# A change to a kernel

A Trainium2 kernel in Tile. Each change is traced through the code before it is run; then its result is given, and at the end why.

## The inputs

From the reference program:

~~~python
D_MODEL = 2048
BATCH = 1
SEQ = 256
DEPTH = 2
HEAD_DIM = 128
N_HEADS_NA = 6
N_HEADS_DIL = 6
N_HEADS_MEM = 4
W_NA = N_HEADS_NA * HEAD_DIM
W_DIL = N_HEADS_DIL * HEAD_DIM
W_MEM = N_HEADS_MEM * HEAD_DIM
MIX_WIDTH = W_NA + W_DIL + W_MEM
IN_SPLITS = (W_NA,) * 4 + (W_DIL,) * 4 + (W_MEM,) * 2
IN_COLS = sum(IN_SPLITS)
N_MEM = 256
GRID_W = 64
NA_WIN_ROWS = 8
NA_WIN_COLS = 16
NA_QCOL_BLOCK = 16
NA_KCOL_BLOCK = 32
DIL_CONFIGS = ((128, 1), (512, 4), (2048, 16))
ROPE_THETA = 10000.0
EPS = 1e-6
NEG = -1e30
SCALE = HEAD_DIM ** -0.5
DEPTH_2 = 1
CHUNK = 64
Q_BLOCK = 128
SSM_WIDTH = 1024
SSM_GROUP = 16
SSM_GROUPS = SSM_WIDTH // SSM_GROUP
SSM_STATE = 64
ATTN_WIDTH = 1024
N_HEADS = 8
HEAD_DIM_2 = ATTN_WIDTH // N_HEADS // 2
V_DIM = 2 * HEAD_DIM_2
IN_WIDTH = SSM_WIDTH + 3 * ATTN_WIDTH + 2 * D_MODEL
_FF_RAW = -(-8 * D_MODEL // 3)
D_FF = -(-_FF_RAW // 256) * 256
N_BUCKETS = 32
MAX_DISTANCE = 128
RMS_EPS = 1e-6
SUBLN_EPS = 1e-5
_drawn_inputs = setup_inputs
def setup_inputs(seed=0):
    out = dict(first_inputs(seed))
    for name, value in second_inputs(seed + 1).items():
        if name != "x":
            out[name + "_2"] = value
    return out
def setup_inputs(seed=0):
    import zlib
    import numpy as np
    out = dict(_drawn_inputs(seed))
    spreads = {}
    factors = {'norm_g': 8.0,
     'na_rpb': 8.0,
     'mem_norm_g': 8.0,
     'norm1_w_2': 3.316,
     'lam_re_2': 64.0,
     'lam_im_2': 40.84,
     'log_step_2': 41.456,
     'ssm_b_re_2': 57.08,
     'ssm_b_im_2': 56.408,
     'ssm_c_re_2': 57.84,
     'ssm_c_im_2': 57.168,
     'b_glu_2': 31.977,
     'q_norm_w_2': 6.792,
     'k_norm_w_2': 6.297,
     'lambda_q1_2': 52.485,
     'lambda_k1_2': 22.852,
     'subln_w_2': 7.052,
     'norm2_w_2': 4.179,
     'lambda_q2_2': 8.0,
     'lambda_k2_2': 8.0}
    for name, (base, spread) in spreads.items():
        noise = np.random.default_rng([zlib.crc32(name.encode()), seed]).standard_normal(out[name].shape)
        drawn = base * np.exp(spread * noise) if base else spread * noise
        out[name] = __import__('jax').numpy.asarray(drawn.astype(out[name].dtype))
    for name, factor in factors.items():
        out[name] = (out[name] * factor).astype(out[name].dtype)
    return out
~~~

## The kernel

This version passes the check below. Parts that the changes do not touch are left out, as marked.

~~~python
import math
from collections import deque
from contextlib import ExitStack
import numpy as np
import concourse.bass as bass
import concourse.tile as tile
from concourse import mybir
from concourse.masks import make_identity
F32 = mybir.dt.float32
F32R = mybir.dt.float32r
AF = mybir.ActivationFunctionType
ALU = mybir.AluOpType
AX = mybir.AxisListType
PSUM = bass.MemoryType.PSUM
DRAM = bass.MemoryType.DRAM
T = 256
D = 2048
EPS = 1e-6
# ... lines 19 to 24 left out
GELU_C = math.sqrt(2.0 / math.pi)
# ... lines 26 to 28 left out
AHEAD = 3
WBUFS = 5
HALVES = ((0, 6), (6, 11))
# ... lines 32 to 50 stand in the diff
            self.step()
class Split:
    def __init__(self, pool, n, tag):
        self.hi = [pool.tile([128, 4, T], F32R, tag=f"{tag}h{i}", name=f"{tag}h{i}") for i in range(n)]
        self.lo = [pool.tile([128, 4, T], F32R, tag=f"{tag}l{i}", name=f"{tag}l{i}") for i in range(n)]
        self.ready = [0] * n
    def fresh(self):
        self.ready = [0] * len(self.ready)
class Stream:
    def __init__(self, nc, plan, wpool, spool):
        self.nc, self.wpool, self.spool = nc, wpool, spool
        self.src = [(w, j) for w in plan for j in range(w.shape[0])]
        self.loaded = deque()
        self.nload = 0
        self.nsplit = 0
        self.pieces = {}
    def load(self, upto):
        while self.nload < min(upto, len(self.src)):
            src, j = self.src[self.nload]
            w = self.wpool.tile([128, 2, 512], F32, tag="w", name="w")
            self.nc.sync.dma_start(out=w, in_=src[j])
            self.loaded.append(w)
            self.nload += 1
    def split(self, upto):
        nc = self.nc
        while self.nsplit < min(upto, len(self.src)):
            self.load(self.nsplit + WBUFS)
            w = self.loaded.popleft()
            hi = self.spool.tile([128, 2, 512], F32R, tag="whi", name="whi")
            lo = self.spool.tile([128, 2, 512], F32R, tag="wlo", name="wlo")
            nc.scalar.copy(hi, w)
# ... lines 82 to 84 left out
def build(tc, nc, A, out, upto=99):
    ctx = ExitStack()
    with ctx:
        ctx.enter_context(tc.manual_schedule())
        _build(ctx, tc, nc, A, out, upto)
def _build(ctx, tc, nc, A, out, upto):
    pool = lambda name, bufs=1, **k: ctx.enter_context(tc.tile_pool(name=name, bufs=bufs, **k))
# ... lines 92 to 97 left out
    stg_p = pool("stg", 4)
    head_p = pool("head", 2)
    sm_p = pool("small", 6)
    bias_p = pool("bias", 2)
    scratch = pool("scratch", 1, space=DRAM)
    bg = Bg(2)
# ... lines 104 to 110 stand in the diff
    VMG = vec[:, 32:48]
    VN1 = vec[:, 48:64]
    VN2 = vec[:, 64:80]
    wqk = const.tile([128, 1], F32, name="wqk")
    nc.vector.tensor_tensor(out=wqk, in0=vec[:, 80:81], in1=vec[:, 81:82], op=ALU.mult)
    nc.vector.tensor_scalar(out=wqk, in0=wqk, scalar1=0.125, scalar2=None, op0=ALU.mult)
    sub8 = const.tile([128, 1], F32, name="sub8")
    nc.vector.tensor_scalar(out=sub8, in0=vec[:, 82:83], scalar1=0.8, scalar2=None, op0=ALU.mult)
    plan = [A["w_mem"][l, c] for l in range(2) for c in range(2)]
    for l in range(2):
        plan += [A["w_in1"][l, c] for c in range(14)]
        plan += [A["w_out1"][l, c] for c in range(4)]
    w2, wp, wa = A["w_in2"], A["w_ps"], A["w_pa"]
    plan += [w2[c] for c in range(10)] + [A["w_glu"][c] for c in range(2)] + [wp[0], wa[0]]
    for j in range(1, 4):
        plan += [w2[8 + 2 * j], w2[9 + 2 * j], wp[j], wa[j]]
    plan += [A["w_out2"][c] for c in range(4)]
    for a, b in HALVES:
        for c in range(a, b):
            plan += [A["w_gate"][c], A["w_up"][c]]
        plan += [A["w_down"][c, 2 * a:2 * b] for c in range(4)]
    st = Stream(nc, plan, wpool, spool)
    pos = [0]
    def att(shape):
        p = att_ps.tile([128, 512], F32, tag="att", name="att")
        n = int(np.prod(shape))
        names = " ".join("abc"[: len(shape)])
        if len(shape) == 1:
            return p[:, 0:n]
        return p[:, 0:n].rearrange(f"p ({names}) -> p {names}", **dict(zip("abc", shape)))
    def linear(src, evac, nk=None):
        ng = nk or len(src.hi)
        ps = lin_ps.tile([128, 2, 512], F32, tag="lin", name="lin")
        nkt = 4 * ng
        for kt in range(nkt):
            g = kt // 4
            if kt % 4 == 0:
                bg.until(lambda: src.ready[g] >= 4)
            i = pos[0] // 2
            st.split(i + 1 + AHEAD)
            hi, lo = st.pieces[i]
            j = pos[0] % 2
            for th in range(2):
                xh = src.hi[g][:, kt % 4, th * 128:(th + 1) * 128]
                xl = src.lo[g][:, kt % 4, th * 128:(th + 1) * 128]
                o = ps[:, th, :]
                nc.tensor.matmul(o, xh, hi[:, j, :], start=(kt == 0), stop=False)
                nc.tensor.matmul(o, xh, lo[:, j, :], start=False, stop=False)
                nc.tensor.matmul(o, xl, hi[:, j, :], start=False, stop=(kt == nkt - 1))
            pos[0] += 1
            if j == 1:
                del st.pieces[i]
            if kt == nkt - 1:
                evac(ps)
            bg.step()
    def to_split(src, dst, kts, scale):
        ps = att([2, 256])
# ... lines 168 to 180 left out
        else:
            for k in range(2):
                s = scale[:, kts + k:kts + k + 1]
                nc.scalar.activation(hi[:, k, :], ps[:, k, :], AF.Copy, scale=s)
                nc.vector.scalar_tensor_tensor(out=lo[:, k, :], in0=ps[:, k, :], scalar=s, in1=hi[:, k, :].bitcast(F32), op0=ALU.mult, op1=ALU.subtract)
        dst.ready[g] += 2
# ... lines 187 to 189 left out
    def sumsq(src, ss, c):
        for th in range(2):
            junk = head_p.tile([128, 512], F32, tag="junk", name="junk")
            nc.scalar.activation(junk, src[:, th, :], AF.Square, accum_out=ss[:, th, c:c + 1])
    def prep(src, c, dst, scale, ss):
        if ss is not None:
            sumsq(src, ss, c)
            yield
        for h in range(2):
            yield from to_split(blocks(src, 2 * h), dst, 4 * c + 2 * h, scale)
    def rstd_of(ss, rs, n, eps):
        m = sm_p.tile([128, 2], F32, tag="ms", name="ms")
        nc.vector.reduce_sum(out=m, in_=ss, axis=AX.X)
        nc.vector.tensor_scalar(out=m, in0=m, scalar1=1.0 / n, scalar2=eps, op0=ALU.mult, op1=ALU.add)
        nc.gpsimd.tensor_tensor(out=rs, in0=m, in1=mhalf[:, 0:2], op=ALU.pow)
    x = [res.tile([128, 2, 512], F32, name=f"x{c}") for c in range(4)]
    hT = Split(res, 4, "hT")
    ss = res.tile([128, 2, 4], F32, name="ss")
    rs = res.tile([128, 2], F32, name="rs")
    rsh = res.tile([128, 2], F32, name="rsh")
    rsf = res.tile([128, 2], F32, name="rsf")
    ssf = res.tile([128, 2, 4], F32, name="ssf")
    a4 = res.tile([128, 2, 2, 32], F32, name="a4")
    def rstd_task(ss, eps=EPS):
        rstd_of(ss, rs, D, eps)
        nc.gpsimd.tensor_scalar(out=rsh, in0=rs, scalar1=0.5, scalar2=None, op0=ALU.mult)
    b1 = ExitStack()
    p1 = b1.enter_context(tc.tile_pool(name="b1", bufs=1))
    yT = Split(p1, 4, "yT")
    mkT = [p1.tile([128, 4, 256], F32, name=f"mkT{l}") for l in range(2)]
# ... lines 220 to 240 stand in the diff
        nc.vector.tensor_tensor(out=x[c][:, 1, :], in0=x[c][:, 1, :], in1=fg, op=ALU.mult)
        yield
        yield from prep(x[c], c, hT, VN1, ss)
        if c == 3:
            rstd_of(ssf, rsf, D, EPS)
            m = sm_p.tile([128, 2], F32, tag="ms", name="ms1")
            nc.vector.reduce_sum(out=m, in_=ss, axis=AX.X)
            nc.vector.tensor_tensor(out=m, in0=m, in1=rsf, op=ALU.mult)
            nc.vector.tensor_tensor(out=m, in0=m, in1=rsf, op=ALU.mult)
            nc.vector.tensor_scalar(out=m, in0=m, scalar1=1.0 / D, scalar2=EPS, op0=ALU.mult, op1=ALU.add)
            nc.gpsimd.tensor_tensor(out=rs, in0=m, in1=mhalf[:, 0:2], op=ALU.pow)
            nc.gpsimd.tensor_tensor(out=rs, in0=rs, in1=rsf, op=ALU.mult)
# ... lines 253 to 265 stand in the diff
    def mk_task(l, t):
        for h in range(0, 4, 2):
            ps = att([2, 256])
            for k in range(2):
                for th in range(2):
                    nc.tensor.transpose(ps[:, k, th * 128:(th + 1) * 128], t[:, th, (h + k) * 128:(h + k + 1) * 128], idn)
            yield
            nc.scalar.copy(mkT[l][:, h:h + 2, :], ps)
# ... lines 274 to 282 stand in the diff
            t = stage()
            scaled(t, ps, rsm)
            bg.add(mk_task(l, t))
# ... lines 286 to 305 stand in the diff
            nc.tensor.transpose(ps[:, 0, th * 128:(th + 1) * 128], qs[:, th, :], idn)
        if kT is None:
            for th in range(2):
                nc.tensor.transpose(ps[:, 1, th * 128:(th + 1) * 128], ks[:, th, :], idn)
        yield
        if kT is None:
            nc.scalar.activation(qk, ps, AF.Copy, scale=SCALE ** 0.5)
            kT = qk[:, 1, :]
        else:
            nc.scalar.activation(qk[:, 0, :], ps[:, 0, :], AF.Copy, scale=SCALE)
        yield
        ps = att([2, 256])
        for th in range(2):
            nc.tensor.matmul(ps[:, th, :], qk[:, 0, th * 128:(th + 1) * 128], kT, start=True, stop=True)
        yield
        s = head_p.tile([128, 2, 256], F32, tag="s", name="s")
        mx = sm_p.tile([128, 2], F32, tag="mx", name="mx")
        sm = sm_p.tile([128, 2], F32, tag="sm", name="sm")
        if b is not None:
            for th in range(2):
                nc.vector.tensor_tensor_reduce(
                    out=s[:, th, :], in0=ps[:, th, :], in1=b[:, th, :], scale=-1.0, scalar=3e38,
                    op0=ALU.add, op1=ALU.min, accum_out=mx[:, th:th + 1])
            for th in range(2):
                nc.scalar.activation(s[:, th, :], s[:, th, :], AF.Exp, bias=mx[:, th:th + 1], scale=-1.0, accum_out=sm[:, th:th + 1])
        else:
            nc.vector.tensor_reduce(out=mx, in_=ps, axis=AX.X, op=ALU.max, negate=True)
            for th in range(2):
                nc.scalar.activation(s[:, th, :], ps[:, th, :], AF.Exp, bias=mx[:, th:th + 1], scale=1.0, accum_out=sm[:, th:th + 1])
        yield
        yield
        ps = att([2, 256])
        for kt in range(2):
            for th in range(2):
                nc.tensor.transpose(ps[:, kt, th * 128:(th + 1) * 128], s[:, th, kt * 128:(kt + 1) * 128], idn)
# ... lines 341 to 345 left out
        ps = att([2, 128])
        for th in range(2):
# ... lines 348 to 355 left out
        for th in range(2):
            tt = t[:, th, 0:w].rearrange("p (u d) -> p u d", d=64)
            t1 = head_p.tile([128, 512], F32, tag="junk", name="rt1")
            t2 = head_p.tile([128, 512], F32, tag="rt", name="rt2")
# ... lines 360 to 369 left out
    for l in range(2):
        S = {}
        O = {}
        def ev_stage(key, nrope=0):
            def ev(ps):
                t = stage()
                S[key] = [t, 0]
                scaled(t, ps, rs)
                if nrope:
                    bg.add(rope(t, nrope))
# ... lines 380 to 406 left out
        def ev_gate(g, kg):
            def ev(ps):
                bg.until(lambda: not glive[0])
                glive[0] = 1
                gt = g_p.tile([128, 2, 512], F32, tag="gt", name="gt")
                for th in range(2):
                    nc.scalar.activation(gt[:, th, :], ps[:, th, :], AF.Tanh, scale=rsh[:, th:th + 1])
                for th in range(2):
                    nc.vector.scalar_tensor_tensor(out=gt[:, th, :], in0=gt[:, th, :], scalar=1.0, in1=ps[:, th, :], op0=ALU.add, op1=ALU.mult)
                bg.add(gate_task(g, kg, gt))
# ... lines 417 to 427 left out
        for g in range(3):
            nr = [HEADS1[4 * g][0] == "dl", HEADS1[4 * g + 2][0] == "dl"]
            linear(hT, ev_stage(f"A{g}", 4 * nr[0]))
            def ev_b(ps):
                ev_stage(f"B{g}", 2 * nr[1])(ps)
                new_o(g)
                S[f"A{g}"].append(2)
                S[f"B{g}"].append(3)
                for i in range(2):
                    a = unit(f"A{g}", 2 * i), unit(f"A{g}", 2 * i + 1), unit(f"B{g}", 2 + i)
                    bias = A["nab"][l, HEADS1[4 * g + i][1]] if HEADS1[4 * g + i][0] == "na" else A["dlb"]
                    bg.add(attend(*a, O[g][0][:, :, i * 128:(i + 1) * 128], bias, None,
                                  lambda g=g: (use(f"A{g}", f"B{g}")(), cnt(g))))
            def ev_c(ps):
                ev_stage(f"C{g}", 2 * nr[1])(ps)
                S[f"C{g}"].append(2)
                for i in range(2, 4):
                    kq = f"B{g}" if i == 2 else f"C{g}"
                    a = unit(kq, 0), unit(kq, 1), unit(f"C{g}", i)
                    bias = A["nab"][l, HEADS1[4 * g + i][1]] if HEADS1[4 * g + i][0] == "na" else A["dlb"]
                    keys = ("B", "C") if i == 2 else ("C",)
                    bg.add(attend(*a, O[g][0][:, :, i * 128:(i + 1) * 128], bias, None,
                                  lambda g=g, keys=keys: (use(*[k + str(g) for k in keys])(), cnt(g))))
            linear(hT, ev_b)
            linear(hT, ev_c)
            linear(hT, ev_gate(*((("M", 0), (0, 1), (1, 2))[g])))
        linear(hT, ev_gate(2, 3))
        hT.fresh()
        def ev_out(c):
            def ev(ps):
                nc.vector.tensor_add(x[c], x[c], ps)
                if l == 0:
                    bg.add(prep(x[c], c, hT, VNG[1], ss))
                    if c == 3:
                        bg.add(iter_task(lambda: rstd_task(ss)))
                else:
                    bg.add(between(c))
            return ev
# ... lines 466 to 472 stand in the diff
            nc.sync.dma_start(out=out[:, :, c * 512:(c + 1) * 512], in_=x[c])
        return
    right = ExitStack()
    oy_p = right.enter_context(tc.tile_pool(name="oy", bufs=1, side="right"))
    OA = [oy_p.tile([128, 2, 512], F32, name=f"oa{g}") for g in range(2)]
    UY = [oy_p.tile([128, 512], F32, name=f"uy{q}") for q in range(4)]
    lamv = oy_p.tile([128, 4, 64], F32, name="lamv")
    nlam = res.tile([128, 1], F32, name="nlam")
    left = ExitStack()
    ssm_p = left.enter_context(tc.tile_pool(name="ssm", bufs=1))
# ... lines 483 to 489 stand in the diff
            j = head_p.tile([128, 64], F32, tag="junk", name="lj")
            nc.vector.tensor_tensor(out=j, in0=lamv[:, 2 * i, :], in1=lamv[:, 2 * i + 1, :], op=ALU.mult)
            nc.vector.reduce_sum(out=e[:, i:i + 1], in_=j, axis=AX.X)
        nc.scalar.activation(e, e, AF.Exp)
        nc.vector.tensor_tensor(out=nlam, in0=e[:, 1:2], in1=e[:, 0:1], op=ALU.subtract)
        nc.vector.tensor_scalar(out=nlam, in0=nlam, scalar1=-LAMBDA_INIT, scalar2=None, op0=ALU.add)
    def ev_u(c):
        def ev(ps):
            t = stage()
            scaled(t, ps, rs)
            bg.add(u_task(c, t))
        return ev
    def u_task(c, t):
        for q in range(2):
            u = UY[2 * c + q].rearrange("p (b k) -> p b k", k=64)
            for th in range(2):
# ... lines 506 to 524 stand in the diff
                for b in range(8):
                    nc.tensor.matmul(ps[:, b, :], cur[r][:, b, :], u[:, b, :], start=True, stop=True)
                    if b == 3:
# ... lines 528 to 570 stand in the diff
            j = head_p.tile([128, 512], F32, tag="junk", name="qj")
            nc.scalar.activation(j[:, 0:w], t[:, th, 0:w], AF.Square)
            r = sm_p.tile([128, 8], F32, tag="qr", name="qr")
            nc.vector.reduce_sum(out=r[:, 0:2 * n], in_=j[:, 0:w].rearrange("p (u d) -> p u d", d=64), axis=AX.X)
            yield
            nc.gpsimd.tensor_scalar(out=r[:, 0:2 * n], in0=r[:, 0:2 * n], scalar1=1.0 / 64, scalar2=EPS, op0=ALU.mult, op1=ALU.add)
            nc.gpsimd.tensor_tensor(out=r[:, 0:2 * n], in0=r[:, 0:2 * n], in1=mhalf[:, 0:2 * n], op=ALU.pow)
            yield
            tt = t[:, th, 0:w].rearrange("p (u d) -> p u d", d=64)
            nc.vector.tensor_tensor(out=tt, in0=tt, in1=r[:, 0:2 * n].rearrange("p (u o) -> p u o", o=1).to_broadcast([128, 2 * n, 64]), op=ALU.mult)
# ... lines 581 to 587 stand in the diff
            for th in range(2):
                nc.tensor.transpose(ps[:, i, th * 128:(th + 1) * 128], a[:, th, :], idn)
# ... lines 590 to 608 stand in the diff
            for th in range(2):
                nc.scalar.activation(e[m][:, th, :], e[m][:, th, :], AF.Exp, bias=mx[:, m, th:th + 1], scale=-1.0, accum_out=sm[:, m, th:th + 1])
# ... lines 611 to 614 left out
        for th in range(2):
# ... lines 616 to 618 left out
        ps = att([2, 256])
        for kt in range(2):
            for th in range(2):
                nc.tensor.transpose(ps[:, kt, th * 128:(th + 1) * 128], e[0][:, th, kt * 128:(kt + 1) * 128], idn)
        yield
        pT = head_p.tile([128, 2, 256], F32, tag="pT", name="pT")
        nc.scalar.copy(pT, ps)
        yield
        ps = att([2, 128])
        for th in range(2):
            for kt in range(2):
                nc.tensor.matmul(ps[:, th, :], pT[:, kt, th * 128:(th + 1) * 128], v[:, kt, :], start=(kt == 0), stop=(kt == 1))
        yield
        for th in range(2):
# ... lines 633 to 636 left out
        for th in range(2):
            j = head_p.tile([128, 128], F32, tag="junk", name="oj")
            nc.scalar.activation(j, o[:, th, :], AF.Square, scale=2.0 ** -32, accum_out=q[:, 0, th:th + 1])
        yield
        nc.gpsimd.tensor_scalar(out=q[:, 1, :], in0=q[:, 0, :], scalar1=2.0 ** 64, scalar2=None, op0=ALU.is_lt)
        nc.gpsimd.tensor_scalar(out=q[:, 0, :], in0=q[:, 0, :], scalar1=2.0 ** 64, scalar2=2.0 ** 57, op0=ALU.min, op1=ALU.mult)
# ... lines 643 to 649 stand in the diff
    S2 = {}
    def ev_qkv(key, n, uses):
        def ev(ps):
            t = stage()
            S2[key] = [t, uses]
            scaled(t, ps, rs)
            bg.add(qknorm(t, n))
        return ev
    hdone = [0, 0]
    def add_heads(g, which):
        places = {0: ("A", 0, "B", 2), 1: ("A", 2, "B", 3), 2: ("B", 0, "C", 2), 3: ("C", 0, "C", 3)}
        def u(key, i):
            return S2[f"{key}{g}"][0][:, :, i * 128:(i + 1) * 128]
        for i in which:
            a, n, b, m = places[i]
            def free(keys={a, b}):
                for k in keys:
                    e = S2[f"{k}{g}"]
                    e[1] -= 1
                    if e[1] == 0:
# ... lines 670 to 690 stand in the diff
    ysT = Split(t_p, 2, "ysT")
    yaT = Split(t_p, 2, "yaT")
    y2 = [t.rearrange("p (t w) -> p t w", t=2) for t in UY]
    def ys_task(scale):
        for q in range(4):
            yield from to_split(blocks(y2[q], 0), ysT, 2 * q, scale)
    def ya_task(g):
        while hdone[g] < 4:
# ... lines 699 to 716 stand in the diff
                nc.scalar.activation(z, z, AF.Tanh, scale=0.5)
                for q in range(2):
                    y = y2[2 * c + q][:, th, :]
# ... lines 720 to 726 stand in the diff
    linear(ysT, ev_glu(0))
    linear(ysT, ev_glu(1))
    ysT.fresh()
    bg.add(ys_task(0.25))
    mT = None
    def m_task(j, a, b):
# ... lines 733 to 735 left out
        live[0] -= 1
        for h in range(2):
            yield from to_split(blocks(a, 2 * h), mT, 4 * j + 2 * h, 0.5)
        live[0] -= 1
    def ev_mix(key, j=None):
        def ev(ps):
            t = gates[key]
            for th in range(2):
                nc.vector.scalar_tensor_tensor(out=t[:, th, :], in0=t[:, th, :], scalar=1.0, in1=ps[:, th, :], op0=ALU.add, op1=ALU.mult)
        return ev
    for j in range(4):
        if j:
            linear(hT, ev_sig("s"))
            linear(hT, ev_sig("a"))
# ... lines 750 to 756 stand in the diff
            mT = Split(m_p, 4, "mT")
        bg.add(m_task(j, gates["s"], gates["a"]))
    hT.fresh()
    r2h = res.tile([128, 2], F32, name="r2h")
    def rstd2():
        rstd_task(ss)
        nc.gpsimd.tensor_tensor(out=r2h, in0=rs, in1=rsh, op=ALU.mult)
    def ev_out2(c):
        def ev(ps):
            for th in range(2):
                nc.vector.scalar_tensor_tensor(out=x[c][:, th, :], in0=x[c][:, th, :], scalar=rsf[:, th:th + 1], in1=ps[:, th, :], op0=ALU.mult, op1=ALU.add)
            bg.add(prep(x[c], c, hT, VN2, ss))
            if c == 3:
                bg.add(iter_task(rstd2))
# ... lines 771 to 777 stand in the diff
    aT = Split(act_p, 6, "aT")
    ff = [None]
    def ev_ffg(ps):
        t = stage()
        for th in range(2):
            nc.scalar.activation(t[:, th, :], ps[:, th, :], AF.Tanh, scale=rsh[:, th:th + 1])
        for th in range(2):
            nc.vector.scalar_tensor_tensor(out=t[:, th, :], in0=t[:, th, :], scalar=1.0, in1=ps[:, th, :], op0=ALU.add, op1=ALU.mult)
        ff[0] = t
    def ff_task(t, i):
        for h in range(2):
            yield from to_split(blocks(t, 2 * h), aT, 4 * i + 2 * h, None)
        live[0] -= 1
    def ev_ffu(i):
        def ev(ps):
            t = ff[0]
            for th in range(2):
                nc.vector.scalar_tensor_tensor(out=t[:, th, :], in0=t[:, th, :], scalar=r2h[:, th:th + 1], in1=ps[:, th, :], op0=ALU.mult, op1=ALU.mult)
            bg.add(ff_task(t, i))
        return ev
    def ev_down(c, last):
        def ev(ps):
            for th in range(2):
                nc.vector.tensor_add(x[c][:, th, :], x[c][:, th, :], ps[:, th, :])
                if last:
                    nc.sync.dma_start(out=out[:, th, c * 512:(c + 1) * 512], in_=x[c][:, th, :])
        return ev
    for a, b in HALVES:
        for i in range(b - a):
            linear(hT, ev_ffg)
            linear(hT, ev_ffu(i))
        for c in range(4):
# ... lines 810 to 816 stand in the diff
        raw_p = stack.enter_context(tc.tile_pool(name="praw", bufs=2, side="right"))
        mul = lambda o, a, b: nc.gpsimd.tensor_tensor(out=o, in0=a, in1=b, op=ALU.mult)
        add = lambda o, a, b: nc.vector.tensor_tensor(out=o, in0=a, in1=b, op=ALU.add)
        sub = lambda o, a, b: nc.vector.tensor_tensor(out=o, in0=a, in1=b, op=ALU.subtract)
        par = p.tile([128, 3, 32], F32, name="spar")
        dsk = p.tile([32, 32], F32, name="dsk")
        pr = p.tile([128, 32, 4], F32, name="pr")
        pi = p.tile([128, 32, 4], F32, name="pi")
# ... lines 825 to 832 stand in the diff
                    W[n] = p.tile([128, 32], F32, name="sw_" + n)
                return W[n]
# ... lines 835 to 837 left out
            li = par[:, 1, :]
            nc.scalar.activation(w("dt"), par[:, 2, :], AF.Exp)
            ts1(w("lr"), par[:, 0, :], -1e-4, ALU.min)
# ... lines 841 to 885 left out
            nc.gpsimd.tensor_copy(a4[:, 0, 0, :], pr[:, :, 3])
            nc.gpsimd.tensor_copy(a4[:, 1, 1, :], pr[:, :, 3])
            nc.gpsimd.tensor_copy(a4[:, 1, 0, :], pi[:, :, 3])
            ts1(a4[:, 0, 1, :], pi[:, :, 3], -1.0, ALU.mult)
# ... lines 890 to 905 stand in the diff
            def cmul(out, ar, ai, br, bi, neg, n):
                v1 = t1[:, 0:4 * n * 32].rearrange("p (b t c) -> p b t c", b=4, c=32)
# ... lines 908 to 913 stand in the diff
            f_r = bc(fr[:, s].rearrange("p (b t c) -> p b t c", t=1, c=1), 1)
# ... lines 915 to 937 stand in the diff
                    nc.tensor.transpose(ps[:, b, :], X[r][:, b].rearrange("p t c -> p (t c)"), idn)
# ... lines 939 to 963 stand in the diff
def iter_task(f):
    f()
# ... lines 966 to 968 left out
    th, p = j // 128, j % 128
# ... lines 970 to 977 left out
def cols_in1():
# ... lines 979 to 986 left out
    def gates(g):
        return [c(3, HEADS1[4 * g + i]) for i in range(4)]
    for g in range(3):
# ... lines 990 to 993 left out
        out += gates(g - 1) if g else [np.arange(mg, mg + 512)]
    out += gates(2)
# ... lines 996 to 1019 left out
def layout(inp):
# ... lines 1021 to 1033 left out
    dr = np.clip(r[None, :] - r[:, None] + 7, 0, 14)
# ... lines 1035 to 1093 left out
~~~

## The check

Each version is built for the chip and then run in the instruction-level simulator with its race detector on. The run must end, and the outputs must be finite and agree with the reference within bounds. A version can fail by a data race, a semaphore race, a deadlock, NaN or inf, wrong values, a read of memory that it has not written, or a refusal by the build. The simulator fills memory that was never written with NaN and refuses most reads of bytes that still belong to an earlier tile. Tile gives a tile its slot at its first write; tiles of one tag take their slots in the order in which the code first writes them, while other ready work may be reordered; a deadlock over slots is found when the kernel is built.

## Change 1, to the kernel above

~~~diff
--- before.py
+++ after.py
@@ -32,19 +32,23 @@
 class Bg:
     def __init__(self, width):
         self.width = width
+        self.now = 0
         self.wait = deque()
         self.live = []
     def add(self, gen):
         self.wait.append(gen)
-    def step(self, n=1):
-        for _ in range(n):
-            while len(self.live) < self.width and self.wait:
-                self.live.append(self.wait.popleft())
-            for g in list(self.live):
+    def idle(self):
+        return not self.live and not self.wait
+    def step(self):
+        self.now += 1
+        while len(self.live) < self.width and self.wait:
+            self.live.append([self.now, self.wait.popleft()])
+        for t in list(self.live):
+            if t[0] <= self.now:
                 try:
-                    next(g)
+                    t[0] = self.now + (next(t[1]) or 1)
                 except StopIteration:
-                    self.live.remove(g)
+                    self.live.remove(t)
     def until(self, cond):
         while not cond():
             assert self.live or self.wait
@@ -104,7 +108,7 @@
     idn = const.tile([128, 128], F32, name="idn")
     make_identity(nc, idn)
     vec = const.tile([128, A["vecs"].shape[1]], F32, name="vec")
-    nc.gpsimd.dma_start(out=vec, in_=A["vecs"])
+    nc.scalar.dma_start(out=vec, in_=A["vecs"])
     mhalf = const.tile([128, 16], F32, name="mhalf")
     nc.vector.memset(mhalf, -0.5)
     VNG = [vec[:, 0:16], vec[:, 16:32]]
@@ -220,21 +224,26 @@
     mv = [p1.tile([128, 2, 512], F32, name=f"mv{l}") for l in range(2)]
     ssm_ = p1.tile([128, 2, 4], F32, name="ssm_")
     rsm = p1.tile([128, 2], F32, name="rsm")
-    st.load(1)
-    mem = []
+    live, olive, glive = [0], [0], [0]
+    def stage(n=512):
+        bg.until(lambda: live[0] < 4)
+        live[0] += 1
+        return stg_p.tile([128, 2, n], F32, tag="stg", name="stg")
+    def release():
+        live[0] -= 1
+    mem = [stage() for c in range(4)]
     for c in range(4):
-        t = stg_p.tile([128, 2, 512], F32, tag="stg", name="mem")
-        nc.gpsimd.dma_start(out=t, in_=A["mem"][c])
-        mem.append(t)
-    for c in range(4):
-        nc.gpsimd.dma_start(out=x[c], in_=A["x"][c])
-    for c in range(4):
-        bg.add(prep(mem[c], c, yT, VMG, ssm_))
-    bg.until(lambda: yT.ready[3] >= 4)
-    rstd_of(ssm_, rsm, D, EPS)
+        nc.scalar.dma_start(out=mem[c], in_=A["mem"][c])
+        st.load(c + 1)
+    def mem_task():
+        for c in range(4):
+            yield from prep(mem[c], c, yT, VMG, ssm_)
+            release()
+        rstd_of(ssm_, rsm, D, EPS)
+    bg.add(mem_task())
     def between(c):
         fg = bias_p.tile([128, 512], F32, tag="bias", name="fg")
-        nc.gpsimd.dma_start(out=fg, in_=A["final_g"][:, c * 512:(c + 1) * 512])
+        nc.sync.dma_start(out=fg, in_=A["final_g"][:, c * 512:(c + 1) * 512])
         sumsq(x[c], ssf, c)
         yield
         nc.gpsimd.tensor_tensor(out=x[c][:, 0, :], in0=x[c][:, 0, :], in1=fg, op=ALU.mult)
@@ -253,13 +262,11 @@
             nc.gpsimd.tensor_scalar(out=rsh, in0=rs, scalar1=0.5, scalar2=None, op0=ALU.mult)
     def prep_all(src, dst, scale, task):
         for c in range(4):
+            nc.scalar.dma_start(out=x[c], in_=A["x"][c])
+        yield 8
+        for c in range(4):
             yield from prep(src[c], c, dst, scale, ss)
         task()
-    live, olive, glive = [0], [0], [0]
-    def stage(n=512):
-        bg.until(lambda: live[0] < 4)
-        live[0] += 1
-        return stg_p.tile([128, 2, n], F32, tag="stg", name="stg")
     def scaled(dst, ps, r):
         nc.scalar.activation(dst[:, 0, :], ps[:, 0, :], AF.Copy, scale=r[:, 0:1])
         nc.vector.tensor_scalar(out=dst[:, 1, :], in0=ps[:, 1, :], scalar1=r[:, 1:2], scalar2=None, op0=ALU.mult)
@@ -274,9 +281,11 @@
             yield
         live[0] -= 1
     prep_pool = ExitStack()
-    par = ssm_params(nc, tc, prep_pool, A, bg, scratch, head_p, att, idn, a4)
+    par = ssm_params(nc, tc, prep_pool, A, bg, scratch, head_p, att, idn, a4, stage, release)
+    bg.width = 3
+    bg.add(par.tasks[0])
     bg.add(prep_all(x, hT, VNG[0], lambda: rstd_task(ss)))
-    for t in par.tasks:
+    for t in par.tasks[1:]:
         bg.add(t)
     for l in range(2):
         def ev_mk(ps):
@@ -286,20 +295,21 @@
         linear(yT, ev_mk)
         linear(yT, lambda ps: scaled(mv[l], ps, rsm))
     yT.fresh()
-    bg.until(lambda: not bg.live and not bg.wait)
+    bg.until(bg.idle)
     prep_pool.close()
+    bg.width = 2
     o_p = b1.enter_context(tc.tile_pool(name="o", bufs=2))
     g_p = b1.enter_context(tc.tile_pool(name="gt", bufs=1))
     p1 = b1.enter_context(tc.tile_pool(name="b1b", bufs=1))
     cos = p1.tile([128, 2, 64], F32, name="cos")
     sin = p1.tile([128, 2, 128], F32, name="sin")
-    nc.gpsimd.dma_start(out=cos, in_=A["cos"])
-    nc.gpsimd.dma_start(out=sin, in_=A["sin"])
+    nc.sync.dma_start(out=cos, in_=A["cos"])
+    nc.sync.dma_start(out=sin, in_=A["sin"])
     def attend(qs, ks, v, o, bias, kT, free):
         b = None
         if bias is not None:
             b = bias_p.tile([128, 2, 256], F32, tag="bias", name="bias")
-            nc.gpsimd.dma_start(out=b, in_=bias)
+            nc.sync.dma_start(out=b, in_=bias)
         qk = head_p.tile([128, 2, 256], F32, tag="qk", name="qk")
         ps = att([2, 256])
         for th in range(2):
@@ -466,7 +476,7 @@
         for c in range(4):
             linear(yT, ev_out(c))
         yT.fresh()
-    bg.until(lambda: not bg.live and not bg.wait)
+    bg.until(bg.idle)
     b1.close()
     if upto == 1:
         for c in range(4):
@@ -483,7 +493,7 @@
     par_p = left.enter_context(tc.tile_pool(name="par", bufs=4))
     scan_p = left.enter_context(tc.tile_pool(name="scan", bufs=3))
     V = ssm_p.tile([128, 2, 32, 64], F32, name="V")
-    nc.gpsimd.dma_start(out=lamv, in_=A["lams"])
+    nc.sync.dma_start(out=lamv, in_=A["lams"])
     def lam_task():
         e = sm_p.tile([128, 2], F32, tag="lam", name="lam")
         for i in range(2):
@@ -506,19 +516,18 @@
                 nc.vector.transpose(out=u[:, :, th * 32:(th + 1) * 32], in_=t[:, th, q * 256:(q + 1) * 256].rearrange("p (b i) -> p b i", i=32))
             yield
         live[0] -= 1
-    def ssm_task():
-        nc.gpsimd.memset(V[:, :, :, 0:1], 0.0)
-        def loads(q, kinds):
-            tiles = []
-            for k in kinds:
-                t = par_p.tile([128, 8, 128], F32, tag="par", name="par")
-                nc.gpsimd.dma_start(out=t, in_=par.dram[k][q])
-                tiles.append(t)
-            return tiles
-        nxt = loads(0, ("br", "bi"))
-        for q in range(4):
-            cur = nxt
-            nxt = loads(q + 1, ("br", "bi")) if q < 3 else None
+    def loads(q, kinds):
+        tiles = []
+        for k in kinds:
+            t = par_p.tile([128, 8, 128], F32, tag="par", name="par")
+            nc.sync.dma_start(out=t, in_=par.dram[k][q])
+            tiles.append(t)
+        return tiles
+    def drive(c):
+        nxt = loads(2 * c, ("br", "bi"))
+        yield 4
+        for q in (2 * c, 2 * c + 1):
+            cur, nxt = nxt, loads(2 * c + 1, ("br", "bi")) if q % 2 == 0 else None
             u = UY[q].rearrange("p (b k) -> p b k", k=64)
             for r in range(2):
                 ps = att([8, 64])
@@ -528,43 +537,50 @@
                         yield
                 yield
                 nc.scalar.copy(V[:, r, 8 * q:8 * q + 8, 1:64], ps[:, :, 0:63])
-        yield
-        nxt = loads(0, ("k", "dr"))
+        sdone[0] += 1
+    def scan():
+        nc.gpsimd.memset(V[:, :, :, 0:1], 0.0)
+        while sdone[0] < 2:
+            yield
         for k in range(1, 63):
             t = scan_p.tile([128, 2, 2, 32], F32, tag="scan", name="scan")
             s = V[:, :, :, k].rearrange("p (o s) b -> p o s b", o=1).to_broadcast([128, 2, 2, 32])
-            nc.vector.tensor_tensor(out=t, in0=s, in1=a4, op=ALU.mult)
-            nc.vector.tensor_tensor(out=V[:, :, :, k + 1], in0=V[:, :, :, k + 1], in1=t[:, :, 0, :], op=ALU.add)
-            nc.vector.tensor_tensor(out=V[:, :, :, k + 1], in0=V[:, :, :, k + 1], in1=t[:, :, 1, :], op=ALU.add)
-            if k % 2 == 0:
+            nc.gpsimd.tensor_tensor(out=t, in0=s, in1=a4, op=ALU.mult)
+            nc.gpsimd.tensor_tensor(out=V[:, :, :, k + 1], in0=V[:, :, :, k + 1], in1=t[:, :, 0, :], op=ALU.add)
+            nc.gpsimd.tensor_tensor(out=V[:, :, :, k + 1], in0=V[:, :, :, k + 1], in1=t[:, :, 1, :], op=ALU.add)
+            if k == 60:
+                bg.add(emit_y(0, loads(0, ("k", "dr"))))
+            yield
+    def emit_y(q, now):
+        kk, dr = now
+        di, = loads(q, ("di",))
+        yield 4
+        u = UY[q].rearrange("p (b k) -> p b k", k=64)
+        ps = att([8, 64])
+        for b in range(8):
+            nc.tensor.matmul(ps[:, b, :], kk[:, b, :], u[:, b, :], start=True, stop=False)
+            nc.tensor.matmul(ps[:, b, :], dr[:, b, :], V[:, 0, 8 * q + b, :], start=False, stop=False)
+            nc.tensor.matmul(ps[:, b, :], di[:, b, :], V[:, 1, 8 * q + b, :], start=False, stop=True)
+            if b % 3 == 2:
                 yield
-        for q in range(4):
-            kk, dr = nxt
-            di, = loads(q, ("di",))
-            u = UY[q].rearrange("p (b k) -> p b k", k=64)
-            ps = att([8, 64])
-            for b in range(8):
-                nc.tensor.matmul(ps[:, b, :], kk[:, b, :], u[:, b, :], start=True, stop=False)
-                nc.tensor.matmul(ps[:, b, :], dr[:, b, :], V[:, 0, 8 * q + b, :], start=False, stop=False)
-                nc.tensor.matmul(ps[:, b, :], di[:, b, :], V[:, 1, 8 * q + b, :], start=False, stop=True)
-                if b % 3 == 2:
-                    yield
-            yield
-            nxt = loads(q + 1, ("k", "dr")) if q < 3 else None
-            y = ps.rearrange("p a b -> p (a b)")
-            w = head_p.tile([128, 512], F32, tag="junk", name="gw")
-            nc.scalar.activation(w, y, AF.Square)
-            nc.vector.tensor_scalar(out=w, in0=w, scalar1=0.044715, scalar2=1.0, op0=ALU.mult, op1=ALU.add)
-            nc.vector.tensor_tensor(out=w, in0=w, in1=y, op=ALU.mult)
-            yield
-            nc.scalar.activation(w, w, AF.Tanh, scale=GELU_C)
-            nc.vector.scalar_tensor_tensor(out=w, in0=w, scalar=1.0, in1=y, op0=ALU.add, op1=ALU.mult)
-            yield
-            g = w.rearrange("p (b k) -> p b k", k=64)
-            o = UY[q].rearrange("p (t b i) -> p t b i", t=2, i=32)
-            for th in range(2):
-                nc.vector.transpose(out=o[:, th], in_=g[:, :, th * 32:(th + 1) * 32])
-            yield
+        if q < 3:
+            bg.add(emit_y(q + 1, loads(q + 1, ("k", "dr"))))
+        yield
+        y = ps.rearrange("p a b -> p (a b)")
+        w = head_p.tile([128, 512], F32, tag="junk", name="gw")
+        nc.scalar.activation(w, y, AF.Square)
+        nc.vector.tensor_scalar(out=w, in0=w, scalar1=0.044715, scalar2=1.0, op0=ALU.mult, op1=ALU.add)
+        nc.vector.tensor_tensor(out=w, in0=w, in1=y, op=ALU.mult)
+        yield 2
+        nc.scalar.activation(w, w, AF.Tanh, scale=GELU_C)
+        nc.vector.scalar_tensor_tensor(out=w, in0=w, scalar=1.0, in1=y, op0=ALU.add, op1=ALU.mult)
+        yield
+        g = w.rearrange("p (b k) -> p b k", k=64)
+        o = UY[q].rearrange("p (t b i) -> p t b i", t=2, i=32)
+        for th in range(2):
+            nc.vector.transpose(out=o[:, th], in_=g[:, :, th * 32:(th + 1) * 32])
+        sdone[0] += 1
+        yield
     def qknorm(t, n):
         w = n * 128
         for th in range(2):
@@ -581,7 +597,7 @@
             yield
     def diff_head(qs, ks, v, o, h, free):
         b = bias_p.tile([128, 2, 256], F32, tag="bias", name="rb")
-        nc.gpsimd.dma_start(out=b, in_=A["relb"][h])
+        nc.sync.dma_start(out=b, in_=A["relb"][h])
         qk = head_p.tile([128, 2, 256], F32, tag="qk", name="qk")
         ps = att([2, 256])
         for i, a in enumerate((qs, ks)):
@@ -590,19 +606,18 @@
         yield
         nc.scalar.activation(qk[:, 0, :], ps[:, 0, :], AF.Copy, scale=wqk)
         nc.vector.tensor_copy(qk[:, 1, :], ps[:, 1, :])
-        yield
-        pss = [att([2, 256]) for _ in range(2)]
-        for th in range(2):
-            for m in range(2):
-                nc.tensor.matmul(pss[m][:, th, :], qk[64 * m:64 * m + 64, 0, th * 128:(th + 1) * 128], qk[64 * m:64 * m + 64, 1, :], start=True, stop=True)
         yield
         e = [head_p.tile([128, 2, 256], F32, tag=t, name="e" + t) for t in ("s", "rt")]
         mx = sm_p.tile([128, 2, 2], F32, tag="mx", name="mx")
         sm = sm_p.tile([128, 2, 2], F32, tag="sm", name="sm")
         for m in range(2):
+            ps = att([2, 256])
+            for th in range(2):
+                nc.tensor.matmul(ps[:, th, :], qk[64 * m:64 * m + 64, 0, th * 128:(th + 1) * 128], qk[64 * m:64 * m + 64, 1, :], start=True, stop=True)
+            yield
             for th in range(2):
                 nc.vector.tensor_tensor_reduce(
-                    out=e[m][:, th, :], in0=pss[m][:, th, :], in1=b[:, th, :], scale=-1.0, scalar=3e38,
+                    out=e[m][:, th, :], in0=ps[:, th, :], in1=b[:, th, :], scale=-1.0, scalar=3e38,
                     op0=ALU.add, op1=ALU.min, accum_out=mx[:, m, th:th + 1])
         yield
         for m in range(2):
@@ -643,7 +658,7 @@
         nc.gpsimd.tensor_scalar(out=q[:, 0, :], in0=q[:, 0, :], scalar1=1e-5, scalar2=None, op0=ALU.add)
         nc.gpsimd.tensor_tensor(out=q[:, 0, :], in0=q[:, 0, :], in1=mhalf[:, 0:2], op=ALU.pow)
         nc.gpsimd.tensor_tensor(out=q[:, 0, :], in0=q[:, 0, :], in1=q[:, 1, :], op=ALU.mult)
-        yield
+        yield 2
         nc.vector.tensor_tensor(out=o, in0=o, in1=q[:, 0, :].rearrange("p (t o) -> p t o", o=1).to_broadcast([128, 2, 128]), op=ALU.mult)
         free()
         yield
@@ -670,21 +685,30 @@
                         live[0] -= 1
                 hdone[g] += 1
             bg.add(diff_head(u(a, n), u(a, n + 1), u(b, m), OA[g][:, :, i * 128:(i + 1) * 128], 4 * g + i, free))
+    gates = {}
+    def ev_sig(key):
+        def ev(ps):
+            t = stage()
+            for th in range(2):
+                nc.scalar.activation(t[:, th, :], ps[:, th, :], AF.Tanh, scale=rsh[:, th:th + 1])
+            gates[key] = t
+        return ev
     lam_task()
+    sdone = [0]
+    bg.width = 3
     linear(hT, ev_u(0))
+    bg.add(drive(0))
     linear(hT, ev_u(1))
-    sdone = [0]
-    def ssm_all():
-        yield from ssm_task()
-        sdone[0] = 1
-    bg.add(ssm_all())
+    bg.add(drive(1))
+    bg.add(scan())
     for g in range(2):
         linear(hT, ev_qkv(f"A{g}", 4, 2))
         linear(hT, ev_qkv(f"B{g}", 2, 3))
         add_heads(g, (0, 1))
         linear(hT, ev_qkv(f"C{g}", 2, 2))
         add_heads(g, (2, 3))
-    bg.until(lambda: sdone[0])
+    linear(hT, ev_sig("s"))
+    bg.until(lambda: sdone[0] == 6)
     left.close()
     left = ExitStack()
     t_p = left.enter_context(tc.tile_pool(name="t2", bufs=1))
@@ -699,18 +723,10 @@
             yield
         for h in range(2):
             yield from to_split(blocks(OA[g], 2 * h), yaT, 4 * g + 2 * h, sub8)
-    gates = {}
-    def ev_sig(key):
-        def ev(ps):
-            t = stage()
-            for th in range(2):
-                nc.scalar.activation(t[:, th, :], ps[:, th, :], AF.Tanh, scale=rsh[:, th:th + 1])
-            gates[key] = t
-        return ev
     def ev_glu(c):
         def ev(ps):
             bgl = bias_p.tile([128, 512], F32, tag="bias", name="bgl")
-            nc.gpsimd.dma_start(out=bgl, in_=A["b_glu"][:, c * 512:(c + 1) * 512])
+            nc.sync.dma_start(out=bgl, in_=A["b_glu"][:, c * 512:(c + 1) * 512])
             for th in range(2):
                 z = head_p.tile([128, 512], F32, tag="rt", name="gz")
                 nc.vector.tensor_tensor(out=z, in0=ps[:, th, :], in1=bgl, op=ALU.add)
@@ -720,7 +736,6 @@
                     nc.vector.scalar_tensor_tensor(out=y, in0=z[:, q * 256:(q + 1) * 256], scalar=1.0, in1=y, op0=ALU.add, op1=ALU.mult)
         return ev
     bg.add(ys_task(0.5))
-    linear(hT, ev_sig("s"))
     bg.add(ya_task(0))
     linear(hT, ev_sig("a"))
     bg.add(ya_task(1))
@@ -750,7 +765,7 @@
         linear(ysT, ev_mix("s"))
         linear(yaT, ev_mix("a"))
         if j == 0:
-            bg.until(lambda: not bg.live and not bg.wait)
+            bg.until(bg.idle)
             right.close()
             right = ExitStack()
             m_p = right.enter_context(tc.tile_pool(name="mT", bufs=1, side="right"))
@@ -771,7 +786,7 @@
         return ev
     for c in range(4):
         linear(mT, ev_out2(c))
-    bg.until(lambda: hT.ready[3] >= 4 and not bg.live and not bg.wait)
+    bg.until(bg.idle)
     left.close()
     right.close()
     act_p = ctx.enter_context(tc.tile_pool(name="act", bufs=1))
@@ -810,7 +825,7 @@
             linear(aT, ev_down(c, b == 11), nk=b - a)
         aT.fresh()
 class ssm_params:
-    def __init__(self, nc, tc, stack, A, bg, scratch, head_p, att, idn, a4):
+    def __init__(self, nc, tc, stack, A, bg, scratch, head_p, att, idn, a4, stage, release):
         self.dram = {k: [scratch.tile([128, 8, 128], F32, name=f"{k}{q}") for q in range(4)]
                      for k in ("br", "bi", "dr", "di", "k")}
         p = stack.enter_context(tc.tile_pool(name="prep", bufs=1, side="right"))
@@ -825,8 +840,8 @@
         fr = p.tile([128, 32], F32, name="fr")
         fi = p.tile([128, 32], F32, name="fi")
         def small():
-            nc.gpsimd.dma_start(out=par, in_=A["s_par"])
-            nc.gpsimd.dma_start(out=dsk, in_=A["s_d"])
+            nc.sync.dma_start(out=par, in_=A["s_par"])
+            nc.sync.dma_start(out=dsk, in_=A["s_d"])
             W = {}
             def w(n):
                 if n not in W:
@@ -890,16 +905,15 @@
             self.small = True
             yield
         def part(e):
-            while not self.small:
-                yield
             q, z = e // 2, 4 * (e % 2)
             s = slice(4 * e, 4 * e + 4)
             braw = raw_p.tile([128, 2, 4, 32], F32, tag="braw", name="braw")
-            nc.gpsimd.dma_start(out=braw, in_=A["s_b"][e])
-            ca = [raw_p.tile([128, 4, 5, 32], F32, tag=f"ca{r}", name=f"ca{r}", bufs=1) for r in range(2)]
+            nc.sync.dma_start(out=braw, in_=A["s_b"][e])
             craw = raw_p.tile([128, 2, 4, 32], F32, tag="craw", name="craw")
-            nc.gpsimd.dma_start(out=craw, in_=A["s_c"][e])
-            yield
+            nc.sync.dma_start(out=craw, in_=A["s_c"][e])
+            yield 3
+            while not self.small:
+                yield
             t1 = head_p.tile([128, 512], F32, tag="rt", name="t1")
             t2 = head_p.tile([128, 512], F32, tag="s", name="t2")
             X = [head_p.tile([128, 4, 4, 32], F32, tag=t, name="X" + t) for t in ("qk", "pT")]
@@ -908,6 +922,7 @@
                 v2 = t2[:, 0:4 * n * 32].rearrange("p (b t c) -> p b t c", b=4, c=32)
                 mul(v1, ar, br)
                 nc.vector.tensor_tensor(out=v2, in0=ai, in1=bi, op=ALU.mult)
+                yield 2 if n > 1 else 1
                 (sub if neg else add)(out, v1, v2)
             def bc(a, n):
                 return a.to_broadcast([128, 4, n, 32])
@@ -915,23 +930,21 @@
             f_i = bc(fi[:, s].rearrange("p (b t c) -> p b t c", t=1, c=1), 1)
             b_r = braw[:, 0].rearrange("p b (t c) -> p b t c", t=1)
             b_i = braw[:, 1].rearrange("p b (t c) -> p b t c", t=1)
-            cmul(X[0][:, :, 3:4, :], f_r, f_i, b_r, b_i, True, 1)
-            cmul(X[1][:, :, 3:4, :], f_r, f_i, b_i, b_r, False, 1)
+            yield from cmul(X[0][:, :, 3:4, :], f_r, f_i, b_r, b_i, True, 1)
+            yield from cmul(X[1][:, :, 3:4, :], f_r, f_i, b_i, b_r, False, 1)
+            nc.vector.tensor_scalar(out=craw[:, 1], in0=craw[:, 1], scalar1=-1.0, scalar2=None, op0=ALU.mult)
             yield
             P = [t[:, s, 2::-1].rearrange("p b (t o) -> p b t o", o=1).to_broadcast([128, 4, 3, 32]) for t in (pr, pi)]
             bb = [bc(x[:, :, 3:4, :], 3) for x in X]
-            cmul(X[0][:, :, 0:3, :], P[0], P[1], bb[0], bb[1], True, 3)
-            cmul(X[1][:, :, 0:3, :], P[0], P[1], bb[1], bb[0], False, 3)
-            yield
-            nc.gpsimd.tensor_copy(ca[0][:, :, 0, :], craw[:, 0])
-            nc.vector.tensor_scalar(out=ca[1][:, :, 0, :], in0=craw[:, 1], scalar1=-1.0, scalar2=None, op0=ALU.mult)
+            yield from cmul(X[0][:, :, 0:3, :], P[0], P[1], bb[0], bb[1], True, 3)
+            yield from cmul(X[1][:, :, 0:3, :], P[0], P[1], bb[1], bb[0], False, 3)
+            ca_ = stage()
+            ca = [ca_[:, r, :].rearrange("p (b t c) -> p b t c", b=4, c=32) for r in range(2)]
             P = [t[:, s, :].rearrange("p b (t o) -> p b t o", o=1).to_broadcast([128, 4, 4, 32]) for t in (pr, pi)]
-            c_ = [bc(x[:, :, 0:1, :], 4) for x in ca]
-            cmul(ca[0][:, :, 1:5, :], P[0], P[1], c_[0], c_[1], False, 4)
-            cmul(ca[1][:, :, 1:5, :], P[0], P[1], c_[1], c_[0], True, 4)
-            yield
-            for r, k in ((0, "dr"), (1, "di")):
-                nc.gpsimd.dma_start(out=self.dram[k][q][:, z:z + 4, :], in_=ca[r][:, :, 1:5, :].rearrange("p b t c -> p b (t c)"))
+            c_ = [bc(craw[:, r].rearrange("p b (t c) -> p b t c", t=1), 4) for r in range(2)]
+            yield from cmul(ca[0], P[0], P[1], c_[0], c_[1], False, 4)
+            yield from cmul(ca[1], P[0], P[1], c_[1], c_[0], True, 4)
+            yield
             for r, k in ((0, "br"), (1, "bi")):
                 ps = att([4, 128])
                 for b in range(4):
@@ -939,25 +952,31 @@
                 yield
                 bt = head_p.tile([128, 4, 128], F32, tag="junk", name="bt")
                 nc.scalar.copy(bt, ps)
-                nc.gpsimd.dma_start(out=self.dram[k][q][:, z:z + 4, :], in_=bt)
+                nc.scalar.dma_start(out=self.dram[k][q][:, z:z + 4, :], in_=bt)
                 yield
+            for r, k in ((0, "dr"), (1, "di")):
+                nc.scalar.dma_start(out=self.dram[k][q][:, z:z + 4, :], in_=ca[r].rearrange("p b t c -> p b (t c)"))
             ps = att([4, 128])
             for b in range(4):
-                for r in range(2):
-                    nc.tensor.matmul(ps[0:32, b, :], X[r][:, b, 3, :], ca[r][:, b, 0:4, :].rearrange("p t c -> p (t c)"), start=(r == 0), stop=(r == 1))
+                for n, rhs in ((0, craw), (1, ca)):
+                    for r in range(2):
+                        m = rhs[:, r, b, :] if n == 0 else rhs[r][:, b, 0:3, :].rearrange("p t c -> p (t c)")
+                        nc.tensor.matmul(ps[0:32, b, 32:128] if n else ps[0:32, b, 0:32], X[r][:, b, 3, :], m, start=(r == 0), stop=(r == 1))
+            release()
             yield
             kt = head_p.tile([128, 4, 128], F32, tag="junk", name="kt")
             nc.gpsimd.memset(kt, 0.0)
-            nc.scalar.copy(kt[0:32], ps[0:32])
             dd = t1[0:32, 0:128].rearrange("p (b c) -> p b c", c=32)
             nc.vector.tensor_tensor(out=dd, in0=dsk[:, s].rearrange("p (b o) -> p b o", o=1).to_broadcast([32, 4, 32]),
                                     in1=idn[0:32, 0:32].rearrange("p (o c) -> p o c", o=1).to_broadcast([32, 4, 32]), op=ALU.mult)
+            yield
+            nc.scalar.copy(kt[0:32], ps[0:32])
             nc.vector.tensor_tensor(out=kt[0:32, :, 0:32], in0=kt[0:32, :, 0:32], in1=dd, op=ALU.add)
             yield
             for t in range(1, 4):
                 nc.vector.tensor_copy(kt[32 * t:32 * t + 32, :, 32 * t:128], kt[0:32, :, 0:128 - 32 * t])
-            yield
-            nc.gpsimd.dma_start(out=self.dram["k"][q][:, z:z + 4, :], in_=kt)
+            yield 2
+            nc.scalar.dma_start(out=self.dram["k"][q][:, z:z + 4, :], in_=kt)
             yield
         self.small = False
         self.tasks = [small()] + [part(e) for e in range(8)]
~~~

### Trace

1. The diff, hunk by hunk.
- `Bg`: tasks get a wake time; `yield n` sleeps n steps; `idle` added.
- DMAs of `vec`, `mem`, `x` move to `nc.scalar`; `fg`, `cos`, `sin`, `bias`, `lamv`, `relb`, `bgl`, `par`, `dsk`, `braw`, `craw` to `nc.sync`.
- `stage` moved up and `release` added; `mem` comes from `stage()` (tag "stg", 4 slots); `rstd_of(ssm_, rsm)` moves into `mem_task`.
- `prep_all` loads `x`, then `yield 8`. `bg.width = 3` during prep.
- `ssm_task` is split into `drive`, `scan` (GpSimd) and `emit_y`; tags "par" (4), "att", "junk"; counter `sdone`.
- `diff_head`: one "att" tile per `m`.
- `ev_sig("s")` moved before `sdone[0] == 6`; width 3 in block 2.
- `part`: `ca` from `stage()`, `craw` negated in place, `cmul` yields, K matmuls split into columns 0:32 and 32:128, scratch stores on `nc.scalar`.

2. DMA queues. Each moved DMA is F32 to F32 with no accumulate or transpose. The Trainium skill, "DMA: Bandwidth & Descriptors", ties only cast and accumulate to GpSimd, so the moves are legal. The dtypes of `A[...]` are set in lines left out.

3. Is `rsm` written, in trace order, before `scaled(t, ps, rsm)`? The queue is `mem_task`, `small`, `prep_all`, parts, all of the first three live at width 3. `prep` with `ss` yields once, and `to_split` yields a number left out. `linear(yT, ev_mk)` waits at kt=12 for `yT.ready[3] >= 4`. `dst.ready[g] += 2` is the last printed line of `to_split`; lines 187 to 189 are left out and hold `blocks`, perhaps one more yield. After the wait, kt = 12, 13 and 14 each call `bg.step()` before `evac` at kt=15. So `release()` and `rstd_of` run within one plain yield of `ready`, ahead of the evacuation.

4. `stage()` from inside a task. `part` calls `stage()`, which calls `bg.until(lambda: live[0] < 4)`, and that steps `bg` from inside a running generator if `live[0]` is 4. Would the running task be re-entered? Its `t[0]` is assigned only after `next` returns, so `t[0] <= now` still holds and `next` on it would raise. Count the holders. A part becomes live only when one of the first three ends, and passes `while not self.small` only after `small` finishes. It then needs about 3+1+1+1+2+2 steps to reach `stage()`. `mem` holds at most 4, but `release()` for c=0 occurs after the first prep, a handful of steps in, long before any part stages.
While `mem_task` is live with `prep_all` (8 steps asleep, then the same four preps), only one place is free for a part: mem at most 3 plus one part gives at most 4 after staging, and the check sees at most 3 before it. Part 1 could enter only after part 0 released.

5. After `mem_task`. `mk_task` is appended behind all eight parts, so its staged tile is held until the parts have all started. `ev_mk` for l=0 holds 1 from step ~16 of the linears, l=1 holds a second from the third linear. Up to three parts are live. Can `live[0]` be 4 when a part calls `stage()`? The caller holds none yet; two mk tiles plus two other parts make 4. A part holds its tile from `stage()` over 2+2+1+4 = 9 steps to `release()`, within a life of roughly 3+7+9+5 = 24 steps. Three parts all inside that 9-step window are needed.
Start times: part 0 starts when `small` or `mem_task` ends, part 1 when the other ends, part 2 when `prep_all` ends, 8 steps after `mem_task`. If `small` ends late, parts 0 and 1 wait on `self.small` and are released together; the third follows `small`'s exit, about 4 steps behind for its `yield 3`. That puts three parts in one window. The yield count of `small` is in lines left out, so the offsets cannot be fixed.

6. The same overlap tests "head" tags with 2 slots. Each part takes one tile each of "rt" (`t1`), "s" (`t2`), "qk", "pT". `t1` lives from its first `mul` to the `dd` read, about 20 of 24 steps. With three parts live at width 3, a third `t1` is first written while two are live. The third write waits for the release of the first `t1`. The build runs under `tc.manual_schedule()`. A cycle forms if the third part's `mul` holds GpSimd while the oldest part still has a `mul`, or its later work depends on one.

7. Run that by hand in steady state. Part life L ≈ 24 steps; a new part C starts when the oldest ends, sleeps 3, and writes `t1` at its age 3. At that moment the other two parts A and B have ages a > b. A's `t1` is released only after the add with `dd` at age ~21. A is past that only if a ≥ 21, which means A ends at nearly the same time as C's predecessor. With three staggered parts the gaps sum to 24; every part needs one of its two companions past age 21 at its own age 3, so a gap of at most about 6 behind it to the next-older end. That cannot hold for all: `prep_all` and `mem_task` end 8 steps apart, and if two parts run in lockstep, the third starts while both are mid-life or they start while it is. Three `t1` tiles are then live in trace order on 2 slots.
C's first instruction on `t1` is the GpSimd `mul`. A still has to trace `nc.gpsimd.memset(kt, 0.0)` at age ~20, and the last reader of A's `t1` is the add into `kt`, which depends on that memset. In trace order the memset stands behind C's blocked `mul` on GpSimd. On VectorE, C's `tensor_tensor(out=v2…)` and its `sub` also stand ahead of A's add with `dd`. That is a cycle if queue order follows the trace. Tile may reorder other ready work, but `manual_schedule` and the counters `live`, `glive` indicate the code relies on trace order for slots.

8. Before the change the width was 2, matching `pool("head", 2)`. Block 2 also goes to width 3: `scan` holds one place for 62 steps, leaving two heads; after it ends, three `diff_head` or `emit_y` tasks can share "qk", "s", "rt", "bias" (2 slots each). `bg.width` is never set back to 2. This is a second place for the same cycle.

9. PSUM in the K matmuls: groups n=0 and n=1 each close before the next `start`, so cleared bits harm no open group. `craw[:, 1]` is negated before `c_` reads it. `sdone` counts 2+4 = 6. `drive(0)` enters behind `u_task` by one step and sleeps 4, while `u_task` needs two steps.

10. Weighing. Data paths close. Three parts on two-slot tags is the first fault met, in prep, and should show as a slot deadlock at build. The re-entry of step 5 is only possible and would be a build error. A pass needs the scheduler to move A's work past C's blocked write. Forecast: deadlock.

Verdict before the run: it deadlocks (chance of passing: 30 in 100).

### Result

The version deadlocked.

~~~text
DeadlockException: Deadlock detected!
Tile t1_785 (needed by I-789, InstTensorTensor from kernel.py::833) is waiting for a slot of tag 'rt' of pool 'head' (bufs=2); all of that tag's slots are held by t1_486, t1_632.
Tile w_834 (needed by I-835, InstDMACopy from kernel.py::75) is waiting for a slot of tag 'w' (without tag= or offset=, a tile's tag is its name) of pool 'w' (bufs=5); all of that tag's slots are held by w_654, w_686, w_724, w_754, w_806.
If the tiles on a line above must be live at the same time, raise bufs= for their tag or give some of them another tag.
  line 1108, in kernel: with tile.TileContext(nc) as tc:
~~~

## Trying a fix

Steps 6 to 8 found it: t1_785 is the third live part's `mul`, t1_486 and t1_632 hold both 'rt' slots; the 'w' line (w_834, five held) follows it. Place three must go with `mem_task`; step 8's twin needs the same once `scan` ends.

~~~diff
--- before.py
+++ after.py
@@ -241,4 +241,5 @@
             release()
         rstd_of(ssm_, rsm, D, EPS)
+        bg.width = 2
     bg.add(mem_task())
     def between(c):
@@ -552,4 +553,5 @@
                 bg.add(emit_y(0, loads(0, ("k", "dr"))))
             yield
+        bg.width = 2
     def emit_y(q, now):
         kk, dr = now
~~~

While `mem_task` lives, `prep_all` lives too, so one part at most runs; afterwards two places remain. `scan` enters before every head and leaves them two places, then takes the third away. Two-slot tags and `braw`/`craw` then fit, and a part sees at most three staged tiles. Remaining risks are left-out yield counts, the 'att' and 'junk' slots with three tasks live, and order faults in the new block 2 that the build error hid. Chance of passing: 76 in 100.

The patched version passed the check.

The pass confirms the cause in prep. The patch cures the fault for the check; it was not run on a chip. It gives up the third place once `mem_task` ends, so `prep_all` then overlaps one part, not two. The block 2 hunk was not tested alone. "t1_785 is the third live part's `mul`": t1_785 is the tile, I-789 the `mul`. "Place three must go": a limit on parts alone would also do.

## Why change 1 failed

The rule comes from the message: tiles of one tag that must be live together need as many slots. Under `tc.manual_schedule()` the older parts' later work likely cannot pass the blocked write, so no slot is released. Before the change `Bg(2)` kept at most two tasks live, as many as `pool("head", 2)` has slots for each tag.

On a chip. The build stops while the instructions are being ordered, so no program exists and nothing reaches a chip.

The trace in hindsight. Steps 6 and 7 decided it. The message settles step 7's doubt on reordering: the third `t1` stayed blocked.

False: step 4, "3+1+1+1+2+2 steps to reach `stage()`" counts from the part's start, not after the `self.small` gate; after it, 7. A part also need not wait until `small` finishes: `self.small = True` stands before the last `yield` of `small`, so a live part can pass the gate one step earlier. Step 5, life "3+7+9+5 = 24": the tail after `release()` is 1+1+1+2+1 = 6, so 25. Step 6, `t1` "about 20 of 24": with `stage()` at 10 and `release()` at 19, `t1` lives from age 3 to 21, 18 steps; step 7's release age 21 and memset age 20 hold. Step 8 counts `emit_y` among the tasks that share "qk", "s", "rt" and "bias": it takes none of them, and its only `head_p` tag is "junk".

Steps 3 and 5 rested on left-out yields; step 5's re-entry did not come first. Step 8's second place was never reached by the failing build, and the patched version closes it, so no run shows whether it deadlocks.

To carry over. When the number of interleaved generator tasks is raised, count for each pool tag the tiles those tasks hold across yields and compare with that tag's `bufs`; when a long task that justified the extra place ends, the place has to go with it, or the tasks that hold such tags need a limit of their own, or the tags need more slots.
